# A change to a kernel

A Trainium2 kernel in raw Bass. Each change is traced through the code before it is run; then its result is given, and at the end why.

## The inputs

From the reference program:

~~~python
D_MODEL = 1024
BATCH = 1
SEQ = 1024
DEPTH = 2
GRID_W = 64
CTX_LEN = 256
D_MIX = 1024
HEAD_DIM = 64
EPS = 1e-6
A_GROUPS = 4
A_WIDTH = A_GROUPS * HEAD_DIM
CHUNK = 128
B_HEADS = 8
B_KV_HEADS = 2
B_GROUP = B_HEADS // B_KV_HEADS
B_WIDTH = B_HEADS * HEAD_DIM
B_KV_WIDTH = B_KV_HEADS * HEAD_DIM
Q_BLOCK = 128
ATTN_SCALE = HEAD_DIM ** -0.5
ROPE_THETA = 10000.0
HALF_ROT = HEAD_DIM // 2
ROPE_FREQS = HALF_ROT // 2
C_HEADS = 4
C_WIDTH = C_HEADS * HEAD_DIM
M_CHUNK = 128
F_BIAS_LO = 3.0
F_BIAS_HI = 6.0
SPLIT_SIZES = (A_WIDTH, A_WIDTH, A_WIDTH,
               B_WIDTH, B_KV_WIDTH, B_KV_WIDTH, B_WIDTH,
               C_WIDTH, C_WIDTH, C_WIDTH, C_WIDTH, C_WIDTH, 4 * C_HEADS)
D_IN = 3 * A_WIDTH + 2 * B_WIDTH + 2 * B_KV_WIDTH + 5 * C_WIDTH + 4 * C_HEADS
DEPTH_2 = 1
GLA_HEADS = 4
GLA_DK = 128
GLA_DV = 256
GLA_RANK = 16
GLA_TAU = 16.0
GLA_CHUNK = 64
GLA_QK = GLA_HEADS * GLA_DK
GLA_V = GLA_HEADS * GLA_DV
RET_HEADS = 4
RET_DK = 128
RET_DV = 256
def setup_inputs(seed=0):
    out = dict(first_inputs(seed))
    for name, value in second_inputs(seed + 1).items():
        if name != "x":
            out[name + "_2"] = value
    return out
def setup_inputs(seed=0):
    import zlib
    import numpy as np
    out = dict(_drawn_inputs(seed))
    spreads = {}
    factors = {'b_s': 8.0,
     'g_q': 8.0,
     'g_k': 8.0,
     'g_head': 5.52,
     'b_router_group_2': 3.547,
     'b_router_expert_2': 3.763}
    for name, (base, spread) in spreads.items():
        noise = np.random.default_rng([zlib.crc32(name.encode()), seed]).standard_normal(out[name].shape)
        drawn = base * np.exp(spread * noise) if base else spread * noise
        out[name] = __import__('jax').numpy.asarray(drawn.astype(out[name].dtype))
    for name, factor in factors.items():
        out[name] = (out[name] * factor).astype(out[name].dtype)
    return out
~~~

## The kernel

This version passes the check below. Parts that the changes do not touch are left out, as marked.

~~~python
from contextlib import ExitStack
import numpy as np
import concourse.bass as bass
from concourse import mybir
F32 = mybir.dt.float32
I32 = mybir.dt.int32
U32 = mybir.dt.uint32
ALU = mybir.AluOpType
ACT = mybir.ActivationFunctionType
AX = mybir.AxisListType.X
NC_T = 2
NL_T = 8
NT = NC_T + NL_T
T = NT * 128
ARENA = 53200
# ... lines 16 to 22 left out
class Signal:
    def __init__(self, sem, step):
        self.sem, self.step, self.n, self.at, self.counted = sem, step, 0, {}, False
    def by(self, *key):
        self.n += self.step
        assert self.at.setdefault(key, self.n) == self.n, key
        return self.sem, self.step
    def of(self, *key):
        return self.sem, (self.at[key] if self.counted else self.at.get(key, 1))
class Own:
    def __init__(self, sem):
        self.sem, self.n = sem, 0
# ... lines 35 to 56 left out
def mm(e, out, pairs):
    n = len(pairs)
    for i, (l, r) in enumerate(pairs):
        ins = e.matmul(out, l, r, start=(i == 0), stop=(i == n - 1))
    return ins
def turn(e, pairs, idn):
    for o, i in pairs:
        ins = e.transpose(o, i, idn)
    return ins
def tile(t):
    return slice(t * 128, (t + 1) * 128)
def half(g):
    return slice(g * 512, (g + 1) * 512)
class Arena:
    def __init__(self, arena):
        self.arena, self.at = arena, 0
# ... lines 73 to 82 left out
def lockstep(units):
    units = list(units)
    while units:
        units = [u for u in units if next(u, units) is not units]
def rounds(units):
    units = list(units)
    while units:
        units = [u for u in units if next(u, units) is not units]
        yield
def spread(work, blocks, gaps):
    for gap in gaps:
        for _ in range(gap):
            next(work, None)
        next(blocks, None)
    for _ in work:
        pass
# ... lines 99 to 106 stand in the diff
        for n in range(len(self.sets)):
            for i in (6, 2, 5, 7, 4):
                yield n, i
            if n + 1 < len(self.sets):
                yield n + 1, 1
            yield n, 3
def staggered(units):
    before = None
    for u in units:
        for x in (u, before, u, before):
            if x is not None:
                next(x, None)
        before = u
    next(before, None)
    next(before, None)
def program(nc, I, out):
    with ExitStack() as ctx:
        arena = ctx.enter_context(nc.sbuf_tensor("arena", [128, ARENA], F32))
# ... lines 125 to 142 left out
        P = [psum[:, i, :] for i in range(8)]
        def a_log1p(e, dst, src):
            ao.seq(e, e.activation(dst, src, ACT.Abs))
            ao.seq(e, e.activation(dst, dst, ACT.Exp, scale=-1.0))
            return e.activation(dst, dst, ACT.Ln, bias=1.0)
        def v_logsig(e, dst, x, log1p):
            return e.scalar_tensor_tensor(dst, x, 0.0, log1p, ALU.min, ALU.subtract)
# ... lines 150 to 159 left out
        al = Arena(arena)
        ident, ones, sel4, bsel, small = al(128), al(128), al(4, 128), al(128), al(64)
# ... lines 162 to 172 left out
        wseq = [("ada", 0, g) for g in range(4)]
        for l in range(DEPTH):
            wseq += [("in", l, g) for g in ((1, 0, 2, 5, 3) if l == 0 else (0, 1, 2, 3, 5))]
            wseq += [("ada",) + a for a in ada_later(l)]
            wseq += [("in", l, 4), ("in", l, 6), ("out", l, 0), ("out", l, 1)]
# ... lines 178 to 184 stand in the diff
        wat[("gg", 1)] = wat[("gg", 3)] = wat[("gg", 0)]
        def weight(name, cols):
            return wslot[wat[name]][:, 0:8 * cols].rearrange("p (k n) -> p k n", k=8)
        def load_w(e, name, src, cols, freed=None):
            if freed is not None:
                e.wait_ge(*freed)
            e.dma_start(weight(name, cols), src).then_inc(*w_in_[wat[name]].by(name))
        def w_ready(name):
            return w_in_[wat[name]].of(name)
        proj, turned, prod = signal("pe_projected"), signal("pe_turned"), signal("pe_multiplied")
        acop, aexp, arst = signal("a_copied"), signal("a_exponentials"), signal("a_rstd")
        vsta, vcop, vmul = signal("v_statistics"), signal("v_copied"), signal("v_products")
        gmul = signal("g_products")
# ... lines 198 to 213 left out
        wlr_in, ot_in = landed("lr_weights_landed"), landed("gated_landed")
        ot_out = [landed(f"gated_stored{i}") for i in range(2)]
        nm_in = [landed(f"gate_rows_landed{i}") for i in range(4)]
        part = signal("pe_block_products")
        bcop = signal("a_block_copied")
        bsum = signal("v_block_sums")
        xsum = signal("g_row_sums")
        wsum = signal("v_weight_sums")
        def pe_block(e, f, n, i):
            pair, wk, w, T = f.sets[n]
            x0, x1 = f.rows(pair)
            S, c = f.sums(pair), f.cols
            lo, hi, L, R = slice(0, 4), slice(4, 8), slice(0, c), slice(c, 2 * c)
            left, right, b = {1: (x0[:, lo], w[:, lo, L], 0), 2: (x0[:, hi], w[:, hi, L], 0),
                              3: (S[:, 3], w[:, hi, R], 2), 4: (x1[:, hi], T[:, 2], 3),
                              5: (S[:, 0], T[:, 0], 2), 6: (S[:, 1], T[:, 1], 1), 7: (S[:, 2], w[:, lo, R], 1)}[i]
            if i in (1, 4, 5, 6) and n == 0:
                f.first(e, i)
            if i == 1:
                e.wait_ge(*w_ready(wk))
                if n:
                    e.wait_ge(*bcop.of(f.key, n - 1, 11))
            elif i == 6:
                e.wait_ge(*wsum.of(wk, 2))
                e.wait_ge(*xsum.of(f.key, pair, 2))
                if n:
                    e.wait_ge(*bsum.of(f.key, n - 1, "u3"))
            elif i == 2:
                e.wait_ge(*bcop.of(f.key, n, 1))
            elif i == 5:
                e.wait_ge(*wsum.of(wk, 1))
                e.wait_ge(*xsum.of(f.key, pair, 1))
                if n:
                    e.wait_ge(*bsum.of(f.key, n - 1, 12))
            elif i == 7:
                e.wait_ge(*wsum.of(wk, 3))
                e.wait_ge(*xsum.of(f.key, pair, 3))
                e.wait_ge(*bsum.of(f.key, n, "u2"))
            elif i == 4:
                e.wait_ge(*wsum.of(wk, 4))
                if n:
                    e.wait_ge(*bsum.of(f.key, n - 1, 21))
            else:
                e.wait_ge(*xsum.of(f.key, pair, 4))
                e.wait_ge(*bsum.of(f.key, n, 22))
            for k in range(4):
                ins = e.matmul(P[f.banks[b]][:, 0:c], left[:, k, :], right[:, k, :], start=(k == 0 and i in (1, 4, 5, 6)),
                               stop=(k == 3), skip_group_check=(i in (2, 3, 7)))
            ins.then_inc(*part.by(f.key, n, i))
        def pe_blocks(e, f):
            for n, i in f.order():
                pe_block(e, f, n, i)
                yield
# ... lines 267 to 280 stand in the diff
                e.wait_ge(*part.of(f.key, n, 6))
                if n:
                    e.wait_ge(*bsum.of(f.key, n - 1, 12))
                e.tensor_tensor(u2, Yb, c1, ALU.add).then_inc(*bsum.by(f.key, n, "u2"))
                yield
                e.wait_ge(*part.of(f.key, n, 7))
                e.tensor_tensor(u3, Yb, c1, ALU.add).then_inc(*bsum.by(f.key, n, "u3"))
                yield
                e.wait_ge(*bsum.of(f.key, n, "u3"))
                e.tensor_tensor(f.dst(e, n, 22), Zb, u3, ALU.add).then_inc(*bsum.by(f.key, n, 22))
                yield
                e.wait_ge(*part.of(f.key, n, 4))
                e.tensor_tensor(f.dst(e, n, 21), Wb, u3, ALU.add).then_inc(*bsum.by(f.key, n, 21))
                yield
                e.wait_ge(*part.of(f.key, n, 3))
# ... lines 296 to 311 stand in the diff
                e.wait_ge(*plain)
            e.tensor_tensor(w[:, lo, R], w[:, hi, R], w[:, lo, R], ALU.subtract).then_inc(*wsum.by(wk, 3))
        def g_row_sums(e, f, pair, freed):
            x0, x1 = f.rows(pair)
            S, lo, hi = f.sums(pair), slice(0, 4), slice(4, 8)
            def free(i):
                if freed is not None:
                    e.wait_ge(*part.of(f.key, freed, i))
            free(5)
            e.tensor_tensor(S[:, 0], x1[:, lo], x1[:, hi], ALU.add).then_inc(*xsum.by(f.key, pair, 1))
            free(6)
            e.wait_ge(*xsum.of(f.key, pair, 1))
            e.tensor_tensor(S[:, 1], S[:, 0], x0[:, lo], ALU.subtract).then_inc(*xsum.by(f.key, pair, 2))
            free(7)
            e.tensor_tensor(S[:, 2], x0[:, lo], x1[:, lo], ALU.subtract).then_inc(*xsum.by(f.key, pair, 3))
            free(3)
            e.wait_ge(*xsum.of(f.key, pair, 2))
            e.tensor_tensor(S[:, 3], x0[:, hi], S[:, 1], ALU.subtract).then_inc(*xsum.by(f.key, pair, 4))
        def sp_setup(e):
            for n, (dst, src) in enumerate(((cvec[:, 0], I["c"]), (cvec[:, 1], I["c2"]), (ident, I["k_ident"]),
# ... lines 332 to 334 left out
                e.dma_start(dst, src).then_inc(*(cv_in if n < 2 else const_in).by(n))
# ... lines 336 to 397 left out
        def v_ada_mod(e, n, g, bank):
            dst = (MODs[0], MODs[1], MOD2)[n]
# ... lines 400 to 403 left out
        al.at = top
# ... lines 405 to 409 left out
        al.at = keep + 18212
        n_ss = al(NT)
        bc1, bu2, bu3 = al(256), al(256), al(256)
        al.at = keep + 9252
# ... lines 414 to 416 left out
        def rows(l, t):
            if l == 0:
                return I["ctx"][tile(t), :] if t < NC_T else I["x"][tile(t - NC_T), :]
            return X1[tile(t), :]
# ... lines 421 to 496 left out
        al.at = keep
# ... lines 498 to 511 left out
        def pe_gm_tile(e, l, t):
# ... lines 513 to 526 left out
            if full:
                if t == tiles_of(l)[0]:
                    e.wait_ge(*w_ready(("in", l, 0)))
# ... lines 530 to 538 left out
        def gm_blocks(l):
            def rows(p):
                return [xnT[:, :, tile(t)] for t in (2 * p, 2 * p + 1)]
            def sums(p):
                return bS
            def first(e, i):
                if i == 1:
                    for t in ((2, 3) if l == 0 else ()):
                        e.wait_ge(*acop.of("norm", 0, t))
                        e.wait_ge(*vcop.of("norm", 0, t))
                    e.wait_ge(*acop.of(*(("gmz", 0, 0) if l == 0 else ("kv", l, 0))))
                elif i == 6:
                    e.wait_ge(*acop.of(*(("gmz", 0, 1) if l == 0 else ("kv", l, 1))))
                elif l == 0:
                    e.wait_ge(*acop.of("gmx", 0, 0 if i == 5 else 1))
            def dst(e, n, q):
                t, j, g = 2 + 2 * (n // 2) + q // 10 - 1, q % 10 - 1, n % 2
                if g and j:
                    return KV[:, t, :]
                if t - 4 in tiles_of(l):
                    e.wait_ge(*vmul.of("gmy", l, t - 4))
# ... lines 560 to 566 stand in the diff
            f = gm_blocks(l)
            for t in ((0, 1) if l == 0 else (1,)):
                pe_gm_tile(e, l, t)
            stream = pe_blocks(e, f)
            next(stream)
            for p in range(1, NT // 2 + 1):
                if p < NT // 2:
                    for i in range(14):
                        next(stream, None)
                        if l == 0 and i in (0, 4) and 2 * p + 2 < NT:
                            pe_norm(e, 2 * p + 2 + i // 4)
                else:
                    e.wait_ge(*w_ready(("in", l, 2)))
                    for t in tiles_of(l)[0:2]:
                        e.wait_ge(*(bsum.of(f.key, gm_set(NT - 1, 1), "u3") if t % 2 else bcop.of(f.key, gm_set(NT - 1, 1), 11)))
                        pe_q(e, l, t)
                if p == 1:
                    e.wait_ge(*stage_in.of("gm", l))
                for t in gm_pair(l, p - 1):
# ... lines 586 to 592 left out
                    ins.then_inc(*prod.by("gm", l, t))
# ... lines 594 to 708 left out
            e.tensor_reduce(st[:, 4:8], q4, AX, ALU.add).then_inc(*vsta.by("gm", l, t))
# ... lines 710 to 730 left out
        def v_gm(e, l):
# ... lines 732 to 740 left out
            if l == 0:
# ... lines 742 to 749 left out
                sums = v_blocks(e, f, (0, 1))
            else:
                for _ in gates:
                    pass
                sums = v_blocks(e, f, (0, 1))
# ... lines 755 to 763 left out
            for p in range(1, NT // 2 + 1):
                if p > 1:
                    sums = v_blocks(e, f, (2 * p - 2, 2 * p - 1) if p < NT // 2 else ())
                spread(rounds([v_gm_tile(e, l, t) for t in gm_pair(l, p - 1)]), sums, BLOCK_GAPS)
        al.at = keep
# ... lines 769 to 780 left out
        def qk_parts(t, kind):
            n = 2 if kind == "k" else 8
            x_ = KV[:, t, 0:128] if kind == "k" else qs[:, t % 4, :]
            y_, z_, st = t1b[:, t % 2, 0:64 * n], t2b[:, t % 2, 0:64 * n], stb[:, t % 2, 0:n]
# ... lines 785 to 818 left out
        def a_qk(e, l):
            def norm(t, kind):
                n, x_, y_, z_, st = qk_parts(t, kind)
# ... lines 822 to 854 left out
        def g_qk(e, l):
            def part(t, kind):
                n, x_, y_, z_, st = qk_parts(t, kind)
# ... lines 858 to 879 left out
        def v_qk(e, l):
            e.wait_ge(*qk_in.of("qk", l))
            def part(t, kind):
                n, x_, y_, z_, st = qk_parts(t, kind)
# ... lines 884 to 956 left out
        al.at = mark
# ... lines 958 to 970 left out
        def sp_att(e, l):
            freed = [proj.of("q", l, NT - 1), proj.of("gate", l, NT - 1, 1), proj.of("gate", l, NT - 1, 1)]
# ... lines 973 to 1061 left out
        def v_att(e, l):
            units, last = att_units(l), None
            for u in range(len(units) + 3):
# ... lines 1065 to 1090 left out
                if x >= 0:
# ... lines 1092 to 1104 left out
                    last = vo.did(ins)
# ... lines 1106 to 1119 left out
                        e.wait_ge(*turned.of("P", l, u - 2, att_tiles(l, u - 2) // 2 - 1))
# ... lines 1121 to 1136 left out
        al.at = keep
# ... lines 1138 to 1148 left out
        al.at = chunk_end
# ... lines 1150 to 1155 left out
        al.at = top
# ... lines 1157 to 1371 left out
            turn(e, [(cols_bank(c), stack[:, tile(c)]) for c in range(NT)], ident).then_inc(*turned.by("cols", l))
# ... lines 1373 to 1839 left out
        def g_out(e, l):
            N = len(tiles_of(l))
# ... lines 1842 to 1849 left out
        al.at = top
        xnT_2 = al(8, T)
        mask_at = al.at - 1024
        lmask, AF = al(8, 128), al(8)
        work = al.at
        OT, Yc = al(8, 1024), al(8, 1024)
        ret_work = al.at
# ... lines 1857 to 1859 left out
        al.at = work
        BF, BB, VT, KT, QT = [0, 0], [0, 0], [0, 0], [0, 0], [0, 0]
# ... lines 1862 to 1884 left out
        raw_z = [Sb[:, 0, 2 * f:2 * f + 2, :].rearrange("p a b -> p (a b)") for f in range(4)] + [LRT[:, 512 * f:512 * f + 512] for f in range(2)]
# ... lines 1886 to 1892 left out
        def due(g, slots, after=0):
            return [(h, i) for h in range(4) for i, s in enumerate(slots) if SLOTS * h + s + after == g]
        def due_next(g, slots, after=0):
            first, later = slots
# ... lines 1897 to 2010 left out
        def a_gla_end(e, h, i):
            b_, order = BB[h % 2], back_order()
# ... lines 2013 to 2070 left out
                 ([(b[:, tile(0)], tmb[:, f % 2, 0:128])] if t >= NC_T else []), ident).then_inc(*turned.by("gla", h, f))
# ... lines 2072 to 2099 left out
        def v_gla_back(e, h, n):
            c, dst = back_order()[n], back_state(h, n + 1)
# ... lines 2102 to 2136 left out
        def v_gla_forth(e, h, c):
            dst = Sf[:, (c + 1) % 2, :]
# ... lines 2139 to 2234 left out
        def pe_gla_gg(e, h, i):
            c, part, wg = NC_T + i // 2, i % 2, weight(("gg", h), 256)
# ... lines 2237 to 2311 left out
        def a_gla_out(e, h, c):
            ts, i = tile(c - NC_T), c % 2
            e.wait_ge(*turned.of("gla_o", h, c))
            if h < 3:
                dst = ost[:, i, :].rearrange("p (j t) -> p j t", j=2)
                if h or c >= NC_T + 2:
                    e.wait_ge(*(ot_out[i].of(h, c - 2) if c >= NC_T + 2 else ot_out[i].of(h - 1, NT - 2 + i)))
            else:
                dst = OT[:, 6:8, ts]
# ... lines 2321 to 2422 left out
        def g_gla(e):
            for g in gla_slots():
# ... lines 2425 to 2428 left out
                    if s % 8:
                        g_gla_differences(e, h, s // 8, s % 8 - 1)
                for h, i in due(g, AT_GATE, 1):
# ... lines 2432 to 2553 stand in the diff
        Sbr, Sfr, ggr, accr = al(NL_T, 256), al(2, 256), al(2, 256), al(2, 128)
        gzr = sel4.rearrange("p (i a) b -> p i (a b)", i=2)
        lm = lmask.rearrange("p a b -> p (a b)")
        tmr = lm[:, 0:512].rearrange("p (a b) -> p a b", a=2)
        tz, ty = lm[:, 512:768], lm[:, 768:1024]
# ... lines 2559 to 2568 stand in the diff
            else:
                e.wait_ge(*vmul.of("ret_s", h - 1, NT - 1))
                e.wait_ge(*gmul.of("ret_q", h - 1, NT - 1))
            e.dma_start(rdm, I["k_rdm"][:, h, :]).then_inc(*stage_in.by("rdm", h))
            e.dma_start(rqd, I["k_rqd"][:, :, h, :]).then_inc(*stage_in.by("ret", h))
# ... lines 2574 to 2579 left out
        def pe_ret_in(e, h):
            w, order = weight(("ret", h), 512), back_order()
            e.wait_ge(*w_ready(("ret", h)))
            for p in range(NT + 1):
                if p < NT:
                    c0 = 0 if p >= NC_T else 128
                    if p >= 2:
                        e.wait_ge(*vcop.of("ret", h, p - 2))
                    mm(e, P[p % 2][:, c0:512], [(xnT_2[:, k, tile(order[p])], w[:, k, c0:512]) for k in range(8)]
                       ).then_inc(*proj.by("ret", h, p))
# ... lines 2590 to 2593 left out
                if p:
                    u = p - 1
                    lat, b = u >= NC_T, P[2 + u % 2]
                    e.wait_ge(*(vmul.of("ret_rope", h, u) if lat else acop.of("ret", h, u)))
# ... lines 2598 to 2608 left out
        def a_ret_in(e, h):
            order = back_order()
# ... lines 2611 to 2633 left out
        def v_ret_in(e, h):
            order = back_order()
# ... lines 2636 to 2640 left out
                    e.tensor_copy(Vr[:, order[p], :], P[i][:, 256:512]).then_inc(*vcop.by("ret", h, p))
# ... lines 2642 to 2656 left out
        def g_ret_in(e, h):
            order = back_order()
# ... lines 2659 to 2691 left out
        def v_ret_back(e, h, n):
            order = back_order()
# ... lines 2694 to 2723 left out
            mm(e, P[5][:, 0:256], [(xnT_2[:, k, tile(c)], wg[:, k, :]) for k in range(8)]).then_inc(*proj.by("rg", h, c))
# ... lines 2725 to 2838 left out
            for h in range(4):
                g_ret_in(e, h)
                g_ret_out(e, h)
# ... lines 2842 to 2853 stand in the diff
                    sp_route(e)
                if t >= 2:
                    e.wait_ge(*vmul.of("out2x", t - 2, 1))
                e.dma_start(xr2[:, t % 2, :], X2[tile(t), :]).then_inc(*rows_in[t % 2].by("res2", t))
            for t in range(NL_T):
                e.wait_ge(*vmul.of("hn", t))
                e.dma_start(HN[tile(t), :], Yc[:, t, :]).then_inc(*hn_out[t].by(t))
        OB = [P[1:3], [P[0], P[3]]]
        def pe_out2(e):
            w = [weight(("out2", g), 512) for g in range(2)]
            for t in range(NL_T + 1):
                if t < NL_T:
                    for g in range(2):
# ... lines 2867 to 2884 stand in the diff
                    pe_logits(e, t - 2)
                if t >= 2:
# ... lines 2887 to 2898 left out
        def pe_logits(e, u):
# ... lines 2900 to 2905 left out
            for k in range(8):
                r = 64 * (k % 2)
                ins = e.matmul(P[6][r:r + 36, 0:128], wr[:, k, :], OT[:, k, tile(u)], start=(k < 2), stop=(k >= 6))
            ins.then_inc(*proj.by("logits", u))
        def pe_logits_turn(e, u):
            e.wait_ge(*vsta.of("foldl"))
            e.wait_ge(*acop.of("logits", u))
            if u:
# ... lines 2914 to 2921 stand in the diff
                    u = t - 1
                    e.wait_ge(*turned.of("hn", u, 0))
                    for j in range(4):
                        ins = e.activation(OT[:, j, tile(u)], P[4][:, tile(j)], ACT.Identity,
                                           bias=MOD2[:, 24 + j, 0:1], scale=AF[:, j:j + 1])
                    ins.then_inc(*acop.by("hn", u))
                if t < NL_T:
# ... lines 2929 to 2934 left out
                    a_inv_root(e, s_, 1024).then_inc(*arst.by("out2", t))
            a_logits(e, NL_T - 1)
        def a_logits(e, u):
# ... lines 2938 to 2942 left out
            for r in (0, 64):
                ins = e.activation(lgT[r:r + 36, :], P[6][r:r + 36, 0:128], ACT.Copy)
# ... lines 2945 to 2950 stand in the diff
                if t < NL_T:
                    for g in range(2):
                        e.wait_ge(*proj.of("out2", t, g))
                        e.tensor_tensor(XO[:, t, half(g)], OB[t % 2][g], gtr2[:, half(g)], ALU.mult
# ... lines 2955 to 2957 left out
                        e.tensor_tensor(XO[:, t, half(g)], XO[:, t, half(g)], xr2[:, t % 2, half(g)], ALU.add
# ... lines 2959 to 2968 left out
                if t < NL_T:
                    s_ = ss2[:, t:t + 1]
                    e.wait_ge(*arst.of("out2", t))
                    e.tensor_scalar(Yc[:, t, :], XO[:, t, :], s_, None, ALU.mult).then_inc(*vmul.by("hn", t))
# ... lines 2973 to 2976 left out
        def v_logits(e, u):
            e.wait_ge(*stage_in.of("route"))
            e.wait_ge(*turned.of("logits", u))
            e.tensor_tensor(LG[:, u, :], P[7][:, 36 * u:36 * u + 36], br, ALU.add).then_inc(*vmul.by("logits", u))
# ... lines 2981 to 3014 left out
        al.at = ret_work
        nx, fr, Xi, Fi, xst, rq, xe, vx, wf, zero, FX = [al(32) for _ in range(11)]
        pj, bs, gs, tmp, cb, cx = al(10, 16), al(2, 36), al(3, 32), al(16, 32), al(16, 15), al(32, 14)
        slT, cmp = al(128), al(32, 32)
        assert al.at <= ret_work + 4096
        al.at = ret_work + 4104
        wr, br, rev, tri, iota, tokid, tk, thr = al(8, 36), al(36), al(36), al(128), al(128), al(8), al(2, 8), al(16)
# ... lines 3022 to 3026 left out
        al.at = late + 512
        em, em2, OH, MS, lgT, foldl = al(8, 32), al(8, 32), al(2, 8, 32), al(8, 32), al(128), al(36)
        assert al.at <= ret_work + 8192
        al.at = ret_work
# ... lines 3031 to 3119 left out
        def v_route(e):
# ... lines 3121 to 3178 left out
            e.tensor_copy(ints[:, 0:64].rearrange("p (a b) -> p a b", a=2), gs[:, 0:2, :]).then_inc(*vsta.by("rows"))
# ... lines 3180 to 3191 left out
            e.tensor_copy(base.rearrange("p (a b) -> p a b", a=2)[:, :, 0:32], bs[:, :, 0:32]).then_inc(*vsta.by("base"))
        xb = [Yc[:, 2 + i, :].rearrange("p (k t) -> p k t", k=8) for i in range(2)]
        yo = [Yc[:, 4 + i, :] for i in range(2)]
# ... lines 3195 to 3201 stand in the diff
                    e.wait_ge(*xgu_in[(n - 1) % 2].of(n - 1))
                load_w(e, ("gu", n), I["w_gu"][tile(n), :].rearrange("p (k n) -> p k n", k=8), 512,
                       freed[n] if n < 3 else proj.of("up", n - 3))
                if n >= 4:
                    e.wait_ge(*prod.of("down", n - 4, 1))
                e.dma_start(arena[:, at_dn[n % 4]:at_dn[n % 4] + 2048], I["w_dn"][tile(n), :]).then_inc(*dn_in[n % 4].by(n))
# ... lines 3208 to 3517 left out
def second_inputs(r, x):
# ... lines 3519 to 3525 left out
    part = [np.arange(o[i], o[i + 1]) for i in range(12)]
    gq, gk, gv, gg, lf, lb, rq, rk, rv, rg, mg, mr = part
# ... lines 3528 to 3536 left out
    r["w_out2"] = _groups(x["w_out_2"][0], halves)
# ... lines 3538 to 3617 left out
def _inputs(x):
# ... lines 3619 to 3628 left out
    cols = [[av, au], [az, bk, bv], [bq], [bz], [ck, cv], [co, cz], [cq, cgp]]
    cols = [np.concatenate(c) for c in cols]
# ... lines 3631 to 3674 left out
~~~

## The check

Each version is built for the chip and then run in the instruction-level simulator with its race detector on. The run must end, and the outputs must be finite and agree with the reference within bounds. A version can fail by a data race, a semaphore race, a deadlock, NaN or inf, wrong values, a read of memory that it has not written, or a refusal by the build. The simulator fills memory that was never written with NaN and refuses most reads of bytes that still belong to an earlier tile.

## Change 1, to the kernel above

~~~diff
--- before.py
+++ after.py
@@ -99,8 +99,8 @@
     for _ in blocks:
         pass
 class Blocks:
-    def __init__(self, key, banks, cols, sets, rows, sums, first, dst):
-        self.key, self.banks, self.cols, self.sets = key, banks, cols, sets
+    def __init__(self, key, banks, cols, sets, rows, sums, first, dst, temps):
+        self.key, self.banks, self.cols, self.sets, self.temps = key, banks, cols, sets, temps
         self.rows, self.sums, self.first, self.dst = rows, sums, first, dst
     def order(self):
         yield 0, 1
@@ -178,7 +178,7 @@
         wseq += [("gla", 0), ("gla", 1), ("gg", 0), ("gla", 2), ("gla", 3), ("gg", 2)]
         wseq += [("bg", 0), ("bgm", 0), ("bg", 1), ("ret", 0), ("bgm", 1), ("rg", 0)]
         wseq += [(n, h) for h in range(1, 4) for n in ("ret", "rg")]
-        wseq += [(n, g) for g in range(2) for n in ("br", "brm")]
+        wseq += [("brm", 0), ("br", 0), ("br", 1), ("brm", 1)]
         wseq += [("out2", 0), ("out2", 1)]
         wseq += [("gu", n) for n in range(NB)]
         wat = {name: n % 3 for n, name in enumerate(wseq)}
@@ -267,14 +267,14 @@
         def a_block_first(e, f, n):
             e.wait_ge(*part.of(f.key, n, 1))
             if n:
-                e.wait_ge(*bsum.of(f.key, n - 1, "u3"))
-            e.activation(bc1[:, 0:f.cols], P[f.banks[0]][:, 0:f.cols], ACT.Copy).then_inc(*bcop.by(f.key, n, 1))
+                e.wait_ge(*bsum.of(f.key, n - 1, 21))
+            e.activation(f.temps[0], P[f.banks[0]][:, 0:f.cols], ACT.Copy).then_inc(*bcop.by(f.key, n, 1))
         def a_block_corner(e, f, n):
             e.wait_ge(*part.of(f.key, n, 2))
             e.activation(f.dst(e, n, 11), P[f.banks[0]][:, 0:f.cols], ACT.Copy).then_inc(*bcop.by(f.key, n, 11))
         def v_blocks(e, f, ns):
             c = f.cols
-            u2, u3, c1 = bu2[:, 0:c], bu3[:, 0:c], bc1[:, 0:c]
+            c1, u2, u3 = f.temps
             Yb, Zb, Wb = [P[b][:, 0:c] for b in f.banks[1:]]
             for n in ns:
                 e.wait_ge(*bcop.of(f.key, n, 1))
@@ -296,16 +296,22 @@
                 e.tensor_tensor(f.dst(e, n, 12), Zb, u2, ALU.add).then_inc(*bsum.by(f.key, n, 12))
                 yield
         BLOCK_GAPS = [0, 4, 0, 1, 2, 1, 4, 0, 1, 1]
-        def v_weight_sums(e, wk, w, T, plain):
+        def v_weight_sums(e, wk, w, T, plain, freed=None):
             c = w.shape[2] // 2
             lo, hi, L, R = slice(0, 4), slice(4, 8), slice(0, c), slice(c, 2 * c)
             e.wait_ge(*w_ready(wk))
+            if freed:
+                e.wait_ge(*part.of(*freed, 5))
             e.tensor_tensor(T[:, 0], w[:, lo, R], w[:, lo, L], ALU.subtract).then_inc(*wsum.by(wk, 1))
             yield
             e.wait_ge(*wsum.of(wk, 1))
+            if freed:
+                e.wait_ge(*part.of(*freed, 6))
             e.tensor_tensor(T[:, 1], w[:, hi, R], T[:, 0], ALU.subtract).then_inc(*wsum.by(wk, 2))
             yield
             e.wait_ge(*wsum.of(wk, 2))
+            if freed:
+                e.wait_ge(*part.of(*freed, 4))
             e.tensor_tensor(T[:, 2], w[:, hi, L], T[:, 1], ALU.subtract).then_inc(*wsum.by(wk, 4))
             yield
             if plain:
@@ -560,7 +566,7 @@
                     e.wait_ge(*prod.of("gm", l, t - 4))
                 return zb[:, t % 4, :] if g else vu[:, t % 4, 256 * j:256 * j + 256]
             sets = [(p, ("in", l, g), weight(("in", l, g), 512), bT[g]) for p in range(1, NT // 2) for g in range(2)]
-            return Blocks(("gm", l), (0, 1, 2, 3), 256, sets, rows, sums, first, dst)
+            return Blocks(("gm", l), (0, 1, 2, 3), 256, sets, rows, sums, first, dst, (bc1, bu2, bu3))
         def gm_freed(l, g):
             return part.of(("gm", l), gm_set(NT - 1, g), 3)
         def pe_gm(e, l):
@@ -2432,122 +2438,241 @@
                     g_gla_gate(e, h, NC_T + i)
                 for h, hf in due(g, AT_QF, 1):
                     g_gla_qf(e, h, hf)
+        gdg = lmask
+        lmf = lmask.rearrange("p a b -> p (a b)")
         al.at = ret_work
-        sg2 = al(2, 512)
+        sgg = al(2, 512)
+        zg6 = al(512)
+        al.at = ret_work + 3584
+        mTg, mSg = al(3, 4, 256), al(4, 4, 128)
+        gslot = raw_z + [zg6, arena[:, ret_work + 11320:ret_work + 11832]]
+        al.at = ret_work
+        rslot = [al(512) for _ in range(8)]
+        sgr, ctmp2 = al(2, 512), al(2, 512)
+        mTr, mSr = al(3, 4, 256), al(4, 4, 128)
+        mtr = al(2, 256)
+        assert al.at <= ARENA
+        gtr2 = arena[:, ret_work:ret_work + 1024]
+        MERGE = {"bg": [("bg", 0, 0), ("bgm", 1, 0), ("bg", 1, 0)],
+                 "br": [("brm", 0, 1), ("br", 0, 0), ("brm", 1, 0), ("br", 1, 0)]}
+        def merge_sets(name):
+            return [(w, g, p) for w, g, p0 in MERGE[name] for p in range(p0, 4)]
+        def merge_at(name, w, g, p):
+            return merge_sets(name).index((w, g, p))
+        def merge_slot(name, t):
+            return (gslot if name == "bg" else rslot)[t]
+        def merge_blocks(name):
+            every_set = merge_sets(name)
+            T, S = (mTg, mSg) if name == "bg" else (mTr, mSr)
+            def rows(n):
+                w, g, p = every_set[n]
+                return [xnT_2[:, :, tile(NC_T + t)] if w[-1] == "m" else OT[:, :, tile(t)] for t in (2 * p, 2 * p + 1)]
+            def sums(n):
+                return S
+            def first(e, i):
+                if name == "bg" and i == 1:
+                    e.wait_ge(*ot_in.of("gla"))
+            def dst(e, n, q):
+                w, g, p = every_set[n]
+                t, c = 2 * p + q // 10 - 1, 256 * (q % 10 - 1)
+                if w[-1] == "m":
+                    if g:
+                        e.wait_ge(*gmul.of("merge", name, 0, t))
+                    return merge_slot(name, t)[:, c:c + 256]
+                if name == "bg":
+                    return Yc[:, t, 512 * g + c:512 * g + c + 256]
+                if p or g:
+                    e.wait_ge(*vmul.of("merge", name, *((g, t - 2) if p else (g - 1, t + 6))))
+                return ctmp2[:, t % 2, c:c + 256]
+            sets = [(n, (w, g), weight((w, g), 512), T) for n, (w, g, p) in enumerate(every_set)]
+            temps = (lmf[:, 0:256], lmf[:, 256:512], lmf[:, 512:768]) if name == "bg" else (mtr[:, 0], mtr[:, 1], mtr[:, 0])
+            return Blocks(("merge", name), (0, 1, 2, 3), 256, sets, rows, sums, first, dst, temps)
+        def merge_freed(name, w, g):
+            return part.of(("merge", name), merge_at(name, w, g, 3), 3)
         def sp_merge(e, name):
             if name == "bg":
                 all_met(e, ("gla",))
                 load_w(e, ("bg", 1), I["w_bg"][1], 512, proj.of("gg", 3, NL_T - 1))
                 load_w(e, ("bgm", 1), I["w_bg_m"][1], 512, proj.of("merge_m", "bg", 0, 6))
                 return
-            load_w(e, ("br", 0), I["w_br"][0], 512, proj.of("rg", 2, NT - 1))
-            load_w(e, ("brm", 0), I["w_br_m"][0], 512, proj.of("ret", 3, NT - 1))
+            load_w(e, ("brm", 0), I["w_br_m"][0], 512, proj.of("rg", 2, NT - 1))
+            load_w(e, ("br", 0), I["w_br"][0], 512, proj.of("ret", 3, NT - 1))
             load_w(e, ("br", 1), I["w_br"][1], 512, proj.of("rg", 3, NT - 1))
-            load_w(e, ("brm", 1), I["w_br_m"][1], 512, proj.of("merge_b", "br", 0, 7))
-        ring = {"bg": 4, "br": 3}
-        gdg = lmask
-        def merge_free(e, name, n):
-            if n >= ring[name]:
-                e.wait_ge(*vmul.of("merge", name, n - ring[name]))
+            load_w(e, ("brm", 1), I["w_br_m"][1], 512, merge_freed("br", "brm", 0))
         def merge_m(e, name, g, t):
-            n, wm = 8 * g + t, weight((name + "m", g), 512)
+            wm = weight((name + "m", g), 512)
             if t == 0:
                 e.wait_ge(*w_ready((name + "m", g)))
-            merge_free(e, name, n)
-            mm(e, P[4 + n % ring[name]], [(xnT_2[:, k, tile(NC_T + t)], wm[:, k, :]) for k in range(8)]
+            mm(e, P[4 + t], [(xnT_2[:, k, tile(NC_T + t)], wm[:, k, :]) for k in range(8)]
                ).then_inc(*proj.by("merge_m", name, g, t))
-        def merge_b(e, name, g, t):
-            n, wb = 8 * g + t, weight((name, g), 512)
-            if t == 0:
-                e.wait_ge(*w_ready((name, g)))
-            merge_free(e, name, n)
-            mm(e, P[n % ring[name]], [(OT[:, k, tile(t)], wb[:, k, :]) for k in range(8)]
-               ).then_inc(*proj.by("merge_b", name, g, t))
+        def merge_gates(name, n):
+            every_set = merge_sets(name)
+            if name == "bg" and n < 4:
+                return 0, (2 * n, 2 * n + 1)
+            if name == "br" and n == 0:
+                return 0, (0, 1)
+            w, g, p = every_set[n - 1] if 0 < n <= len(every_set) else ("", 0, 0)
+            return (g, (2 * p, 2 * p + 1)) if w[-1:] == "m" else (0, ())
+        def merge_z(name, g, t):
+            if g == 0 and t in ((6, 7) if name == "bg" else (0, 1)):
+                return P[t if name == "bg" else 4 + t]
+            return merge_slot(name, t)
+        def merge_outs(name, n):
+            w, g, p = merge_sets(name)[n]
+            return (g, (2 * p, 2 * p + 1)) if w[-1] != "m" else (0, ())
         def pe_merge(e, name):
-            if name == "bg":
-                e.wait_ge(*ot_in.of("gla"))
-            for g in range(2):
-                for t in range(NL_T):
-                    turns = g and t >= 2 and name == "br"
-                    if turns and t == 2:
-                        pe_y2_turn(e, 0)
-                    if t >= 2 and (g or name == "br"):
-                        merge_m(e, name, g, t)
-                    if turns:
-                        pe_y2_turn(e, t - 1)
-                    merge_b(e, name, g, t)
-                    if g and t == 0 and name == "br":
-                        pe_gate_row2(e)
-                    if g and t == 1:
-                        merge_m(e, name, g, 0)
-                        merge_m(e, name, g, 1)
+            f = merge_blocks(name)
+            for n, i in f.order():
+                pe_block(e, f, n, i)
+                if name == "br" and i == 4 and n == merge_at("br", "br", 1, 1):
+                    pe_gate_row2(e)
+                if name == "br" and i in (5, 4) and n >= merge_at("br", "br", 1, 2):
+                    pe_y2_turn(e, 2 * (n - merge_at("br", "br", 1, 2)) + (i == 4))
+            if name == "br":
+                for t in (NL_T - 4, NL_T - 3):
+                    pe_y2_turn(e, t)
         def pe_gate_row2(e):
             e.wait_ge(*vsta.of("gate_row2"))
             for j in range(8):
-                ins = e.matmul(P[7 if j >= 4 else 3][:, tile(j % 4)], ones, gdg[:, j, :], start=True, stop=True)
+                ins = e.matmul(P[4 + j // 4][:, tile(j % 4)], ones, gdg[:, j, :], start=True, stop=True)
             ins.then_inc(*prod.by("gate_row2"))
         def pe_y2_turn(e, t):
-            e.wait_ge(*gmul.of("merge", "br", 8 + t))
+            e.wait_ge(*gmul.of("merge", "br", 1, t))
             for h in range(2):
                 if t:
                     e.wait_ge(*(vcop if h else acop).of("y2", t - 1))
-                else:
-                    e.wait_ge(*acop.of("gate_row2"))
-                turn(e, [(P[7 if h else 3][:, tile(j)], Yc[:, t, tile(4 * h + j)]) for j in range(4)], ident
+                turn(e, [(P[6 + h][:, tile(j)], Yc[:, t, tile(4 * h + j)]) for j in range(4)], ident
                      ).then_inc(*turned.by("y2", t, h))
         def a_y2(e, t):
             e.wait_ge(*turned.of("y2", t, 0))
-            e.activation(OT[:, 0:4, tile(t)], P[3].rearrange("p (j t) -> p j t", j=4), ACT.Copy).then_inc(*acop.by("y2", t))
+            e.activation(OT[:, 0:4, tile(t)], P[6].rearrange("p (j t) -> p j t", j=4), ACT.Copy).then_inc(*acop.by("y2", t))
         def v_y2(e, t):
             e.wait_ge(*turned.of("y2", t, 1))
             e.tensor_copy(OT[:, 4:8, tile(t)], P[7].rearrange("p (j t) -> p j t", j=4)).then_inc(*vcop.by("y2", t))
-        def merge_z(name, n):
-            return raw_z[n] if name == "bg" and n < 6 else P[4 + n % ring[name]]
         def a_merge(e, name):
-            for n in range(16):
-                g, t = n // 8, n % 8
-                turns = g and t >= 2 and name == "br"
-                if n == 8 and name == "br":
+            f, tmp = merge_blocks(name), sgg if name == "bg" else sgr
+            N, last = len(f.sets), merge_at(name, name, 1, 0)
+            a_block_first(e, f, 0)
+            for n in range(N):
+                g, ts = merge_gates(name, n)
+                if name == "bg" and n == 0:
+                    for t in ts:
+                        a_log1p(e, tmp[:, t % 2, :], merge_z(name, g, t)).then_inc(*aexp.by("merge", name, g, t))
+                a_block_corner(e, f, n)
+                if name == "br" and n > last + 1:
+                    a_y2(e, 2 * (n - last) - 4)
+                if name == "bg" and n == 0:
+                    for t in ts:
+                        a_merge_exp(e, name, g, t)
+                else:
+                    for t in ts:
+                        if n:
+                            for q in (11, 12) if t % 2 == 0 else (21, 22):
+                                if merge_z(name, g, t) is merge_slot(name, t) and (g or name == "br"):
+                                    e.wait_ge(*(bcop if q == 11 else bsum).of(f.key, n - 1, q))
+                        elif name == "br":
+                            e.wait_ge(*proj.of("merge_m", name, g, t))
+                        if t >= 2 or g:
+                            e.wait_ge(*vsta.of("merge", name, *((g, t - 2) if t >= 2 else (g - 1, t + 6))))
+                        a_log1p(e, tmp[:, t % 2, :], merge_z(name, g, t)).then_inc(*aexp.by("merge", name, g, t))
+                if n + 1 < N:
+                    a_block_first(e, f, n + 1)
+                if not (name == "bg" and n == 0):
+                    for t in ts:
+                        a_merge_exp(e, name, g, t)
+                if name == "br" and n == last + 2:
                     e.wait_ge(*prod.of("gate_row2"))
+                    for t in (0, 1):
+                        e.wait_ge(*gmul.of("merge", "br", 1, t))
                     for h in range(2):
-                        ins = e.activation(gtr2[:, half(h)], P[7 if h else 3], ACT.Copy)
+                        ins = e.activation(gtr2[:, half(h)], P[4 + h], ACT.Copy)
                     ins.then_inc(*acop.by("gate_row2"))
-                if turns and t == 2:
-                    a_y2(e, 0)
-                e.wait_ge(*proj.of("merge_m", name, g, t))
-                if n >= 2:
-                    e.wait_ge(*(vmul if name == "bg" else gmul).of("merge", name, n - 2))
-                a_log1p(e, sg2[:, t % 2, :], merge_z(name, n)).then_inc(*aexp.by("merge", name, n))
-                e.wait_ge(*vsta.of("merge", name, n))
-                e.activation(sg2[:, t % 2, :], sg2[:, t % 2, :], ACT.Exp).then_inc(*aexp.by("merges", name, n))
-                if turns:
-                    a_y2(e, t - 1)
+                if name == "br" and n > last + 1:
+                    a_y2(e, 2 * (n - last) - 3)
+            if name == "br":
+                for t in (NL_T - 4, NL_T - 3):
+                    a_y2(e, t)
+        def a_merge_exp(e, name, g, t):
+            z = merge_slot(name, t)
+            e.wait_ge(*vsta.of("merge", name, g, t))
+            e.activation(z, z, ACT.Exp).then_inc(*aexp.by("merges", name, g, t))
         def v_merge(e, name):
-            for n in range(16):
-                g, t = n // 8, n % 8
-                s = sg2[:, t % 2, :]
-                turns = g and t >= 2 and name == "br"
-                if n == 8 and name == "br":
+            f, tmp = merge_blocks(name), sgg if name == "bg" else sgr
+            T = mTg if name == "bg" else mTr
+            N, last = len(f.sets), merge_at(name, name, 1, 0)
+            def weights(n, after):
+                w, g, p = merge_sets(name)[n]
+                plain = proj.of("merge_m", "br", 0, 1) if w == "brm" and g == 0 else None
+                return v_weight_sums(e, (w, g), weight((w, g), 512), T, plain, after)
+            for _ in weights(0, None):
+                pass
+            for n in range(N):
+                g, ts = merge_gates(name, n)
+                new = weights(n + 1, (f.key, n)) if n + 1 < N and f.sets[n + 1][1] != f.sets[n][1] else iter(())
+                sums = v_blocks(e, f, (n,))
+                next(sums)
+                for t in ts:
+                    s = merge_slot(name, t)
+                    e.wait_ge(*aexp.of("merge", name, g, t))
+                    v_logsig(e, s, merge_z(name, g, t), tmp[:, t % 2, :]).then_inc(*vsta.by("merge", name, g, t))
+                if name == "br" and n == last:
                     for j in range(8):
                         ins = e.tensor_scalar(gdg[:, j, :], ident, MOD2[:, 16 + j, 0:1], None, ALU.mult)
                     ins.then_inc(*vsta.by("gate_row2"))
-                if turns and t == 2:
-                    v_y2(e, 0)
-                e.wait_ge(*aexp.of("merge", name, n))
-                v_logsig(e, s, merge_z(name, n), s).then_inc(*vsta.by("merge", name, n))
-                if turns:
-                    v_y2(e, t - 1)
-                e.wait_ge(*aexp.of("merges", name, n))
-                e.wait_ge(*proj.of("merge_b", name, g, t))
-                e.tensor_tensor(Yc[:, t, half(g)] if name == "bg" else s, P[n % ring[name]], s, ALU.mult
-                                ).then_inc(*vmul.by("merge", name, n))
+                next(sums)
+                if name == "br" and n > last + 1:
+                    v_y2(e, 2 * (n - last) - 4)
+                next(sums)
+                next(new, None)
+                next(new, None)
+                next(sums)
+                next(new, None)
+                for _ in sums:
+                    pass
+                for _ in new:
+                    pass
+                if name == "br" and n > last + 1:
+                    v_y2(e, 2 * (n - last) - 3)
+                g, ts = merge_outs(name, n)
+                for t in ts:
+                    if name == "bg" and g == 0:
+                        continue
+                    s = merge_slot(name, t)
+                    for q in (12,) if t % 2 == 0 else (21, 22):
+                        e.wait_ge(*bsum.of(f.key, n, q))
+                    if t % 2 == 0:
+                        e.wait_ge(*bcop.of(f.key, n, 11))
+                    e.wait_ge(*aexp.of("merges", name, g, t))
+                    y_ = Yc[:, t, half(g)]
+                    e.tensor_tensor(*((y_, y_, s) if name == "bg" else (s, ctmp2[:, t % 2, :], s)), ALU.mult
+                                    ).then_inc(*vmul.by("merge", name, g, t))
+            if name == "br":
+                for t in (NL_T - 4, NL_T - 3):
+                    v_y2(e, t)
         def g_merge(e, name):
-            for n in range(16):
-                g, t = n // 8, n % 8
-                if name == "br":
-                    y_ = Yc[:, t, half(g)]
-                    e.wait_ge(*vmul.of("merge", name, n))
-                    e.tensor_tensor(y_, y_, sg2[:, t % 2, :], ALU.add).then_inc(*gmul.by("merge", name, n))
+            f = merge_blocks(name)
+            N = len(f.sets)
+            def outs(n):
+                g, ts = merge_outs(name, n)
+                for t in ts:
+                    y_, s = Yc[:, t, half(g)], merge_slot(name, t)
+                    if name == "br":
+                        e.wait_ge(*vmul.of("merge", name, g, t))
+                        e.tensor_tensor(y_, y_, s, ALU.add).then_inc(*gmul.by("merge", name, g, t))
+                    elif g == 0:
+                        for q in (12,) if t % 2 == 0 else (21, 22):
+                            e.wait_ge(*bsum.of(f.key, n, q))
+                        if t % 2 == 0:
+                            e.wait_ge(*bcop.of(f.key, n, 11))
+                        e.wait_ge(*aexp.of("merges", name, g, t))
+                        e.tensor_tensor(y_, y_, s, ALU.mult).then_inc(*gmul.by("merge", name, g, t))
+            if name == "bg":
+                e.wait_ge(*ot_in.of("gla"))
+            for n in range(N):
+                g_row_sums(e, f, n, n - 1 if n else None)
+                if n:
+                    outs(n - 1)
+            outs(N - 1)
         al.at = ret_work
         Vr, KD, qTr, kTr = al(NT, 256), al(NT, 2, 128), al(NL_T * 128), al(T)
         rope2, rdm, rqd, rkd = al(2, 256), al(128), al(2, 128), small[:, 0:16]
@@ -2559,10 +2684,10 @@
         QFr, rst2 = rope2, small[:, 16:32]
         def sp_ret(e, h):
             load_w(e, ("ret", h), I["w_ret"][h], 512,
-                   (proj.of("merge_b", "bg", 0, 7), proj.of("ret", 0, NT - 1), proj.of("rg", 0, NT - 1),
+                   (merge_freed("bg", "bg", 0), proj.of("ret", 0, NT - 1), proj.of("rg", 0, NT - 1),
                     proj.of("rg", 1, NT - 1))[h])
             load_w(e, ("rg", h), I["w_rg"][h], 256,
-                   proj.of("merge_b", "bg", 1, 7) if h == 0 else proj.of("ret", h - 1, NT - 1))
+                   merge_freed("bg", "bg", 1) if h == 0 else proj.of("ret", h - 1, NT - 1))
             if h == 0:
                 all_met(e, ("merged", "bg"))
                 e.dma_start(rkd, I["k_rkd"]).then_inc(*stage_in.by("rkd"))
@@ -2842,12 +2967,11 @@
         al.at = ret_work
         al.at = ret_work + 1024
         xr2, sq2, ss2 = al(2, 1024), al(1024), al(NL_T)
-        gtr2 = arena[:, ret_work + 8192 + 2048:ret_work + 8192 + 3072]
         XO = xnT_2.rearrange("p k t -> p (k t)")[:, 0:8192].rearrange("p (t n) -> p t n", t=8)
         gtr3 = xnT_2.rearrange("p k t -> p (k t)")[:, 8192:9216]
         def sp_out2(e):
-            load_w(e, ("out2", 0), I["w_out2"][0], 512, proj.of("merge_m", "br", 0, 7))
-            load_w(e, ("out2", 1), I["w_out2"][1], 512, proj.of("merge_b", "br", 1, 7))
+            load_w(e, ("out2", 0), I["w_out2"][0], 512, merge_freed("br", "br", 0))
+            load_w(e, ("out2", 1), I["w_out2"][1], 512, merge_freed("br", "br", 1))
             e.wait_ge(*acop.of("gate_row2"))
             for t in range(NL_T):
                 if t == 2:
@@ -2867,18 +2991,17 @@
                         if t >= 2:
                             e.wait_ge(*vmul.of("out2g", t - 2, g))
                         elif t:
-                            e.wait_ge(*acop.of("y2", NL_T - 1))
-                            e.wait_ge(*vcop.of("y2", NL_T - 1))
+                            e.wait_ge(*(bsum if g else bcop).of(("merge", "br"), len(merge_sets("br")) - 1, 21 if g else 11))
                         else:
                             e.wait_ge(*w_ready(("out2", g)))
-                            e.wait_ge(*vmul.of("merge", "br", 13 + g))
+                            e.wait_ge(*bsum.of(("merge", "br"), len(merge_sets("br")) - 1, 12 if g else "u3"))
                         if g == 0:
                             e.wait_ge(*acop.of("y2", t))
                             e.wait_ge(*vcop.of("y2", t))
                         mm(e, OB[t % 2][g], [(OT[:, k, tile(t)], w[g][:, k, :]) for k in range(8)]
                            ).then_inc(*proj.by("out2", t, g))
-                        if t == 0 and g == 0:
-                            pe_y2_turn(e, NL_T - 1)
+                        if t < 2 and g:
+                            pe_y2_turn(e, NL_T - 2 + t)
                         if g == 0 and t >= 2:
                             pe_logits(e, t - 2)
                 else:
@@ -2914,8 +3037,9 @@
                 e.wait_ge(*vmul.of("logits", u - 1))
             e.matmul(P[7][:, 36 * u:36 * u + 36], lgT, foldl, start=True, stop=True).then_inc(*turned.by("logits", u))
         def a_out2(e):
-            a_y2(e, NL_T - 1)
             for t in range(NL_T + 1):
+                if t < 2:
+                    a_y2(e, NL_T - 2 + t)
                 if t >= 2:
                     a_logits(e, t - 2)
                 if t:
@@ -2945,6 +3069,7 @@
             ins.then_inc(*acop.by("logits", u))
         def v_out2(e):
             e.tensor_tensor(foldl, ident[:, 0:36], ident[:, 64:100], ALU.add).then_inc(*vsta.by("foldl"))
+            v_y2(e, NL_T - 2)
             v_y2(e, NL_T - 1)
             e.wait_ge(*acop.of("gate_row2"))
             for t in range(NL_T + 1):
@@ -3195,7 +3320,7 @@
         hd = [Yc[:, 0, 256 * i:256 * i + 256] for i in range(2)]
         hT = [Yc[:, 0, 512 + 256 * i:768 + 256 * i].rearrange("p (f t) -> p f t", f=2) for i in range(2)]
         def sp_experts(e):
-            freed = [proj.of("merge_m", "br", 1, 7), proj.of("out2", 7, 0), proj.of("out2", 7, 1)]
+            freed = [merge_freed("br", "brm", 1), proj.of("out2", 7, 0), proj.of("out2", 7, 1)]
             e.wait_ge(*proj.of("logits", NL_T - 1))
             for n in range(NB):
                 if n >= 3:
~~~

### Trace

1. Hunks in order.
- `Blocks` gains `temps`.
- `wseq` reorders the br weights to brm0, br0, br1, brm1.
- `a_block_first` waits on 21 rather than "u3" and writes `f.temps[0]`; `v_blocks` takes c1, u2, u3 from `temps`.
- `v_weight_sums` gains `freed`.
- `gm_blocks` passes (bc1, bu2, bu3).
- The merge stage becomes seven-product blocks on banks 0-3. Its new buffers are `sgg`, `zg6`, `mTg`, `mSg`, `gslot`, `rslot`, `sgr`, `ctmp2`, `mTr`, `mSr`, `mtr`, and `gtr2` moves to `ret_work`.
- `sp_ret`, `sp_out2` and `sp_experts` get new freeing waits.
- The out2 and y2 turns are shifted.

2. `temps` for "br" is (mtr0, mtr1, mtr0), so c1 and u3 share bytes. Does the next c1 destroy u3? u3 is read by 22 and then 21. `a_block_first(n)` waits `bsum.of(f.key, n - 1, 21)`, which follows both on the vector queue. u2 reads c1 before u3 overwrites it in place: u3 waits for part 7, and product 7 waits `bsum` "u2". The new wait on 21 closes it. It adds no cycle, because 21 needs only part 4, issued before product (n+1, 1).

3. Weight slots, counting bg0 as 0: bg0 0, bgm0 1, bg1 2, ret0 0, bgm1 1, rg0 2, ret1 0, rg1 1, ret2 2, rg2 0, ret3 1, rg3 2, brm0 0, br0 1, br1 2, brm1 0, out2_0 1, out2_1 2, gu0 0. Each `load_w` frees the matching owner: brm0 by rg2, br0 by ret3, br1 by rg3, brm1 by brm0, out2_0 by br0, out2_1 by br1, gu0 by brm1. Product 3 is the last of a set, so `merge_freed` covers all seven products. PE's `wsum` waits cover the vector reads of those weights.

4. Sets. bg: bg0 0-3, bgm1 4-7, bg1 8-11. br: brm0 p1-3 at 0-2, br0 3-6, brm1 7-10, br1 11-14, so `last` = 11. In `a_merge`, trip n=1 of br runs log1p on tiles 2, 3 after bcop 11 and bsum 12, 21, 22 of set 0. The vector's logsig waits `aexp`, and the exp waits `vsta`. Could block_first(n+1), which waits 21 of n, stall the logsig? Logsig needs only the log1p issued before it, so no cycle forms.

5. The wait `proj.of("merge_m", name, g, t)` is gone for bg. At n=3 ACT reads P[6] and P[7]. It has just passed `part.of(f.key, 3, 2)`, and the Trainium skill, on TensorE, says matmuls start and complete in program order. The producers are in left-out lines; if they precede `pe_merge` on PE, the read is ordered. `merge_m` indexes P[4 + t], which is legal for t up to 3; its remaining callers are not printed.

6. y2 and gate rows. gate_row2 writes P[4] and P[5] after product (12, 4). y2 turns 0, 1, 2, 3 follow (13, 5), (13, 4), (14, 5), (14, 4); turns 4 and 5 follow the whole product loop, so they come after (14, 3); turns 6 and 7 sit in `pe_out2`. Turn t waits `gmul.of("merge", "br", 1, t)`. For t=0 this comes from outs(11) on GpSimd, after g_row_sums(12), and needs only products up to (12, 1) from set 12. No deadlock appears. The out2 banks wait u3 for P1, 12 for P2, 11 for P0 and 21 for P3, each the last reader of its bank.

7. Space for br, as offsets from `ret_work`: rslot[t] at 512t to 4096, sgr to 5120, ctmp2 to 6144, mTr to 9216, mSr to 11264, mtr to 11776. An assert guards the end. The last `gslot` reaches 11832; `ret_work` itself is not printed, so that total cannot be formed.

8. What later shares those bytes? `gtr2` is 0..1024, that is rslot[0] and rslot[1]. ACT waits `gmul` for t = 0, 1 before writing it. `xr2` is at 1024..3072: `xr2[:, 0]` covers rslot[2] and [3], and `xr2[:, 1]` covers rslot[4] and [5]. The old `sg2` ended at 1024, so this overlap is new.

9. When does SP write `xr2`? `sp_out2` waits part(2's-successor br0 last, 3), then part(14, 3) for out2_1, then `acop.of("gate_row2")`. It then issues the rows of t=0 and t=1 with no further wait; the `vmul.of("out2x", ...)` wait starts at t=2.

10. Correcting the first index in step 9: `merge_freed("br", "br", 0)` is part(6, 3). The later wait, part(14, 3), is the one that decides.

11. For `xr2[:, 0]`: are the adds reading rslot[2] and [3] done? PE runs turn 2 after (14, 5) and turn 3 after (14, 4). Those wait `gmul` for t = 2 and 3, both ahead of (14, 3). SP's wait therefore orders them.

12. For `xr2[:, 1]`: the last readers of rslot[4] and [5] are GpSimd's `e.tensor_tensor(y_, y_, s, ALU.add)` for g=1, t=4 and 5, in outs(13). The loop runs g_row_sums(14) first and outs(13) after it. Product (14, 3) waits `xsum` (14, 4) and `bsum` (14, 22). `xsum` (14, 4) is incremented before outs(13) starts. On the vector side, `dst` for set 14 waits `vmul` of t = 4, 5, which precedes those adds rather than following them. Turns 4 and 5, the PE instructions that wait on these `gmul` values, come after (14, 3). `gate_row2` waits only t = 0, 1 and is issued at n=13. No chain runs from these adds to the DMA of t=1.

13. Could timing hide it? The two adds are 512 elements each, queued right behind the row sum that releases (14, 3). The DMA follows four matmuls, one weight load and one other row load. The two are close in time, and nothing orders them. A late add would put residual rows into Yc.

14. Weighing: the weights, banks, slots and new in-place temporaries hold on the printed lines, and no cycle was found. The DMA into `xr2[:, 1]` against GpSimd's reads of rslot[4] and rslot[5] is unordered on every schedule. The forecast is that the race detector reports a data race there.

Verdict before the run: it fails with a data race (chance of passing: 14 in 100).

### Result

The version failed with a data race.

~~~text
RaceCondition: Single-core race (core 0)
WRITE(arena) without proper synchronization with prior op READ(arena) which is Pool instruction #905, but this WRITE is only synchronized with Pool instructions through #904. The current op is SDMA packets on HWDGE queue of SP (qSPDynamicHW) engines 0,1,2,3,4,5,6,7,8,9,10,11,12,13,14,15 (#276 on engine 0).
Prior Instruction I-34990 :  PL TensorTensor wait:S[v_products]>=888 out=[dt.float32@arena_set+37688:[[53200, 128], [1, 512]]] in=[dt.float32@arena_set+37688:[[53200, 128], [1, 512]], dt.float32@arena_set+43320:[[53200, 128], [1, 512]]] op=AluOpType.add  update:S[g_products]++1
Current Instruction I-36046 :  SP DMACopy out=[dt.float32@arena_set+43320:[[53200, 128], [1, 1024]]] in=[dt.float32@x2_scratch_set+131072:[[1024, 128], [1, 1024]]] queue=qSPDynamicHW mode=Copy oob_is_err=True cce_op=AluOpType.bypass single_packet=False ant_dge_precooked=True  update:S[rows_landed1]+=16
~~~

## Trying a fix

Step 12 found it. The SP write at 43320 (source offset 131072, row tile 1) is `xr2[:, 1]` over rslot[4] and rslot[5]; Pool #905 is the t=4 add, and SP is ordered only through #904. SP must wait for the t=5 add, which also covers t=4.

~~~diff
--- before.py
+++ after.py
@@ -2979,4 +2979,6 @@
                 if t >= 2:
                     e.wait_ge(*vmul.of("out2x", t - 2, 1))
+                elif t:
+                    e.wait_ge(*gmul.of("merge", "br", 1, 5))
                 e.dma_start(xr2[:, t % 2, :], X2[tile(t), :]).then_inc(*rows_in[t % 2].by("res2", t))
             for t in range(NL_T):
~~~

GpSimd increments `gmul` in program order, so the count for t=5 covers both adds before the row load of t=1. No deadlock appears: neither add needs that load, and both out2 weight loads are issued earlier. `sq2` over rslot[6] and rslot[7] is likely safe, since `v_y2` of tile 7 precedes the residual work. The remaining risk is a later hidden race in left-out lines, or values out of bounds; a pass is more likely. Chance of passing: 77 in 100.

The patched version passed the check.

The check passed: the t=1 row load now waits for the adds of tiles 4 and 5. The patched version was not run on a chip. The patch cures the fault and gives up only the overlap of those adds with that load and with what SP issues after it; the merge stage of the change stays whole. `turned.of("y2", 5, 0)` would order it too, but later. The forecast's word on `sq2` was a guess at left-out lines; the pass reports no fault there.

## Why change 1 failed

The case turns on a wait that is met one instruction before the reader it should cover. Before the change, the old `sg2` ended at `ret_work + 1024`, where `xr2` begins, so that layout kept the unchanged DMA line apart from the gates.

The rule comes from the message. The Trainium skill, in its architecture page, calls unsynchronised access to the same memory a real hazard, so a chip could add residual rows into `Yc`; not run.

The trace in hindsight. The forecast was right, by the true cause. Step 12 decided it. The message names the t=4 add; t=5's `rslot[5]` lies in the same write, but no run names that pair.

One step is false in its words. Step 2: "21 needs only part 4". It also reads u3, so parts 6 and 7 and `bcop` of n come first, and `f.dst` adds waits. Products 6, 7 and 4 all precede (n+1, 1), so the no-cycle finding stands. Step 5 rested on left-out producers of P[6] and P[7]. The unformed total of step 7 now follows: the message puts `ret_work` at 41272, so the last `gslot` ends at 53104, under 53200.

To carry over. When a change moves buffers onto a region that a later stage loads by DMA, list the last read or write of each slot and find a wait in the DMA's chain that comes after that access, not only after an earlier instruction on its queue.
